# A change to a kernel

A Trainium2 kernel in raw Bass. Each change is traced through the code before it is run; then its result is given, and at the end why.

## The inputs

From the reference program:

~~~python
D_MODEL = 1024
BATCH = 1
SEQ = 1024
DEPTH = 1
N_META = 16
GRID_W = 64
BRANCH_W = D_MODEL // 2
D_MIX = 3 * BRANCH_W
NORM_EPS = 1e-6
NA_HD = 64
NA_HEADS = BRANCH_W // NA_HD
WIN_R = 8
WIN_C = 16
GLA_HEADS = 4
GLA_DV = BRANCH_W // GLA_HEADS
GLA_DK = GLA_DV // 2
GLA_KW = GLA_HEADS * GLA_DK
GLA_LR = 16
GLA_NORMALIZER = 16.0
GLA_CHUNK = 64
GLA_NORM_EPS = 1e-5
RW_N = 64
RW_HEADS = BRANCH_W // RW_N
RW_W_LORA = 64
RW_A_LORA = 64
RW_V_LORA = 32
RW_GN_EPS = 64e-5
CONV_W = 3
NA_COLS = 4 * BRANCH_W
GLA_COLS = 2 * GLA_KW + 2 * BRANCH_W + 2 * GLA_LR
RW_SHIFT_COLS = 3 * BRANCH_W + 2 * RW_W_LORA + 2 * RW_A_LORA
RW_COLS = RW_SHIFT_COLS + BRANCH_W
P_IN = NA_COLS + GLA_COLS + RW_COLS
_first_inputs = first_inputs
_narrow_inputs = first_inputs
DEPTH_2 = 2
N_MIXERS = 2
HEAD_DIM = 64
N_Q_HEADS = D_MODEL // HEAD_DIM
N_KV_HEADS = N_Q_HEADS // 4
GQA_GROUP = N_Q_HEADS // N_KV_HEADS
WINDOW = 128
BLOCK = 128
ROT_DIM = HEAD_DIM // 4
ROPE_THETA = 500000.0
def setup_inputs(seed=0):
    out = dict(first_inputs(seed))
    for name, value in second_inputs(seed + 1).items():
        if name != "x":
            out[name + "_2"] = value
    return out
def setup_inputs(seed=0):
    import zlib
    import numpy as np
    out = dict(_drawn_inputs(seed))
    spreads = {}
    factors = {'attn_sink_2': 64.0, 'lru_b_rgate_2': 55.421, 'lru_b_igate_2': 33.595}
    for name, (base, spread) in spreads.items():
        noise = np.random.default_rng([zlib.crc32(name.encode()), seed]).standard_normal(out[name].shape)
        drawn = base * np.exp(spread * noise) if base else spread * noise
        out[name] = __import__('jax').numpy.asarray(drawn.astype(out[name].dtype))
    for name, factor in factors.items():
        out[name] = (out[name] * factor).astype(out[name].dtype)
    return out
~~~

## The kernel

This version passes the check below. Parts that the changes do not touch are left out, as marked.

~~~python
from contextlib import ExitStack, contextmanager
import numpy as np
import concourse.bass as bass
from concourse import mybir
F32 = mybir.dt.float32
I32 = mybir.dt.int32
U32 = mybir.dt.uint32
ALU = mybir.AluOpType
ACT = mybir.ActivationFunctionType
AX = mybir.AxisListType
P = 128
D = 1024
KD = D // P
SEQ = 1024
META = 16
CH = 64
X0 = CH
M0 = X0 - META
COLS = X0 + SEQ
NT = SEQ // P
NC = SEQ // CH
SPANS = [(M0, 5 * CH + META), (6 * CH, 6 * CH), (12 * CH, 5 * CH)]
SEQ_SPANS = [(X0, 512), (X0 + 512, 512)]
HALVES = [(0, 512), (512, 512)]
BW = 512
NA_COLS, GLA_COLS = 4 * BW, 3 * BW + 32
RW0 = NA_COLS + GLA_COLS
HALF = (slice(0, 64), slice(64, 128))
WIN_R, WIN_C = 8, 16
RPB_R, RPB_C = 2 * WIN_R - 1, 2 * WIN_C - 1
RPB_PAD = CH
NEG = -1e30
RB = 4
# ... lines 34 to 36 left out
NE, FF, CAP = 16, 1024, 128
# ... lines 38 to 42 left out
        self.sem, self.n = sem, 0
    def up(self, by=1):
        self.n += by
        return self.sem, by
    def now(self):
        return self.sem, self.n
# ... lines 49 to 59 left out
    def sb(self, name, shape, dt=F32):
        return self.own(name, shape, dt)
    def sem(self, name):
        t = Tally(self.ctx.enter_context(self.nc.semaphore(f"{name}_{self.number}")))
        self.tallies.append(t)
        return t
# ... lines 66 to 68 left out
        for first in [n for n in numbers if n - 1 not in numbers]:
# ... lines 70 to 79 left out
        st = Stage(k, sb, ctx)
        yield st
        st.restart()
def constants(k, sb):
    gp, done = k.nc.gpsimd, k.constants_done
# ... lines 85 to 90 left out
    def keep_where(ap, cols, base, col, part):
        gp.wait_ge(*done.now())
        gp.affine_select(out=ap, in_=ap, compare_op=ALU.is_ge, fill=0.0, base=base, pattern=[[col, cols]],
                         channel_multiplier=part).then_inc(*done.up())
# ... lines 95 to 99 left out
    for name, sign in (("upto64", 1), ("from64", -1)):
        m = filled(name, CH, 1.0)
        for h in HALF:
            keep_where(m[h, :], CH, 0, sign, -sign)
    m = filled("halves", P, 0.0)
    for h in HALF:
# ... lines 106 to 109 left out
def block_one_norm(k, c, ps, io, hnT, sb):
    nc = k.nc
    with stage(k, sb) as st:
        gcol = st.sb("norm_g_cols", [P, KD])
        xt, dump, stat = ([st.sb(f"{n}{u}", [P, w]) for u in range(4)]
# ... lines 115 to 117 left out
        squared, meaned, rooted, inverted = st.sem("squared"), st.sem("meaned"), st.sem("rooted"), st.sem("inverted")
        scaled, turned, stored = st.sem("scaled"), st.sem("turned"), st.sem("hnT_stored")
        n = NT + 1
        rows = [P] * NT + [META]
        col = [slice(X0 + t * P, X0 + (t + 1) * P) for t in range(NT)] + [slice(M0, X0)]
        src = [io["x"][0, t * P:(t + 1) * P, :] for t in range(NT)] + [io["meta"]]
        def sync(sp):
            sp.dma_start(gcol[:, :], io["norm_g_cols"]).then_inc(*g_in.up(16))
            for i in range(n):
                if i >= 4:
                    sp.wait_ge(turned.sem, i - 3)
                sp.dma_start(xt[i % 4][0:rows[i], :], src[i]).then_inc(*x_in[i % 4].up(16))
        def gpsimd(gp):
            gp.memset(hnT[:, :, 0:M0], 0.0).then_inc(*zeroed.up())
        def scalar(ac):
            for k in range(n + 1):
                if k < n:
                    u, r = k % 4, rows[k]
                    ac.wait_ge(x_in[u].sem, 16 * (k // 4 + 1))
                    ac.activation(dump[u][0:r, :], xt[u][0:r, :], ACT.Square,
                                  accum_out=stat[u][0:r, 0:1]).then_inc(*squared.up())
                if k >= 1:
                    u, r = (k - 1) % 4, rows[k - 1]
                    ac.wait_ge(meaned.sem, k)
                    ac.activation(stat[u][0:r, 0:1], stat[u][0:r, 0:1], ACT.Sqrt).then_inc(*rooted.up())
        def vector(ve):
            ve.wait_ge(g_in.sem, 16)
            ve.wait_ge(zeroed.sem, 1)
            for k in range(n + 2):
                if k < n:
                    u, r = k % 4, rows[k]
                    ve.wait_ge(squared.sem, k + 1)
                    ve.tensor_scalar(stat[u][0:r, 0:1], stat[u][0:r, 0:1], 1.0 / D, 1e-6, ALU.mult,
                                     ALU.add).then_inc(*meaned.up())
                if 1 <= k <= n:
                    u, r = (k - 1) % 4, rows[k - 1]
                    ve.wait_ge(rooted.sem, k)
                    ve.reciprocal(stat[u][0:r, 1:2], stat[u][0:r, 0:1]).then_inc(*inverted.up())
                    ve.wait_ge(*inverted.now())
                    ve.tensor_scalar(xt[u][0:r, :], xt[u][0:r, :], stat[u][0:r, 1:2], None,
                                     ALU.mult).then_inc(*scaled.up())
                if k >= 2:
                    u, r = (k - 2) % 4, rows[k - 2]
                    ve.wait_ge(turned.sem, k - 1)
                    for half in range(2):
                        part = ps[2 * u + half][:, 0:512].rearrange("p (b t) -> p b t", b=4)[:, :, 0:r]
                        g = gcol[:, 4 * half:4 * half + 4].unsqueeze(2).broadcast_to([P, 4, r])
                        ve.tensor_tensor(hnT[:, 4 * half:4 * half + 4, col[k - 2]], part, g,
                                         ALU.mult).then_inc(*stored.up())
        def tensor(pe):
            for i in range(n):
                u, r = i % 4, rows[i]
                pe.wait_ge(scaled.sem, i + 1)
                if i >= 4:
                    pe.wait_ge(stored.sem, 2 * (i - 3))
                for b in range(KD):
                    t = pe.transpose(ps[2 * u + b // 4][:, (b % 4) * P:(b % 4) * P + r],
                                     xt[u][0:r, b * P:(b + 1) * P], c["ident"][0:r, 0:r])
                t.then_inc(*turned.up())
        sync(nc.sync)
        gpsimd(nc.gpsimd)
        scalar(nc.scalar)
        vector(nc.vector)
        tensor(nc.tensor)
def project(pe, ps, w, src, spans, banks, out_rows=P):
    for j, (col, n) in enumerate(spans):
        for d in range(KD):
            m = pe.matmul(ps[banks + j][0:out_rows, 0:n], w[:, d, 0:out_rows], src[:, d, col:col + n], start=d == 0,
                          stop=d == KD - 1)
        yield m
def w_blocks(w):
    return w.rearrange("(k p) c -> p k c", p=P)
@contextmanager
def loop(st, n):
    st.restart()
    with st.nc.Fori(0, n) as i:
        yield i
        st.restart()
# ... lines 196 to 233 stand in the diff
                           [[-1 if e == 0 else 1, CH]], 0)
            gp.wait_ge(*g.now())
            gp.tensor_tensor(edge[:, 0, :], edge[:, 0, :], edge[:, 1, :], ALU.add).then_inc(*g.up())
            gp.wait_ge(*g.now())
# ... lines 238 to 390 stand in the diff
    gp.wait_ge(*done.now())
    for d, at in ((0, 0), (1, CH - 1)):
        gp.memset(keep[:, d, :].rearrange("p (c t) -> p c t", t=CH)[:, :, at:at + 1], 0.0).then_inc(*done.up())
    return keep
def chunk_sums(ve, out, x, keep, d):
    if d == 0:
        return [ve.tensor_tensor_scan(out[:, :], keep[:, 0, :], x[:, :], 0.0, ALU.mult, ALU.add)]
    back = slice(COLS - 1, X0 - 1, -1)
    return [ve.tensor_tensor_scan(out[:, 0:X0], keep[:, 0, 0:X0], x[:, 0:X0], 0.0, ALU.mult, ALU.add),
            ve.tensor_tensor_scan(out[:, back], keep[:, 1, back], x[:, back], 0.0, ALU.mult, ALU.add)]
def chunk_ends(ve, out, e, d):
    x = e[:, :].rearrange("p (c t) -> p c t", t=CH)
    if d == 0:
        return [ve.tensor_copy(out[:, :], x[:, :, CH - 1])]
    return [ve.tensor_copy(out[:, 0:1], x[:, 0:1, CH - 1]), ve.tensor_copy(out[:, 1:], x[:, 1:, 0])]
def by_chunk(ap):
    return ap.rearrange("p (c t) -> p c t", t=CH)
def gla_branch(k, c, ps, io, hnT, mix, sb):
    nc = k.nc
    with stage(k, sb) as st:
        wb = [st.sb(f"w_block{i}", [P, KD, P]) for i in range(4)]
        q, kk = st.sb("gla_q", [P, COLS]), st.sb("gla_k", [P, COLS])
        vT = st.sb("gla_v", [P, NC + 1, 2, CH])
        gd = [st.sb(f"gla_gd{d}", [META, COLS]) for d in range(2)]
        up, upb, upp = st.sb("gla_up", [16, 2, 2 * P]), st.sb("gla_up_bias", [P, 2, 2]), st.sb("gla_up_pair", [16, 2, P])
        ng = st.sb("gla_norm", [P, 1])
        gate, o = st.sb("gla_gate", [P, 2, SEQ]), st.sb("gla_out", [P, 2, SEQ])
        lw, cum, tmp, qe, ke = ([st.sb(f"gla_{n}{d}", [P, COLS]) for d in range(2)]
                                for n in ("log_decay", "sums", "tmp", "qe", "ke"))
        dec = [st.sb(f"gla_dec{d}", [P, NC + 1]) for d in range(2)]
        q2, k2, vc, kt, vt, at, ds = ([st.sb(f"gla_{n}{d}", [P, RB, P]) for d in range(2)]
                                      for n in ("q2", "k2", "vc", "kt", "vt", "at", "ds"))
        S = [st.sb(f"gla_state{d}", [P, RB + 1, P]) for d in range(2)]
        w3, base = w_blocks(io["w_in"][0]), NA_COLS
        both = lambda name: [st.sem(f"{name}{d}") for d in range(2)]
        g, small_in = st.sem("gla_setup"), st.sem("gla_small_in")
        w_in = [st.sem(f"gla_w_in{i}") for i in range(4)]
        projected, copied = st.sem("projected"), st.sem("copied")
        paired, ranked, biased = st.sem("up_paired"), both("low_rank"), both("biased")
        lowered, logged, zeroed, logsig, summed = both("lowered"), both("logged"), both("zeroed"), both("log_sigmoid"), both("summed")
        grown, ended, state0, scaled = both("grown"), both("ended"), both("state_zeroed"), st.sem("scaled")
        sig, gated, ozero = st.sem("sigmoid"), st.sem("gated"), st.sem("out_zeroed")
        vc_done, spread, mixed, masked = both("vc_done"), both("spread"), both("mixed"), both("masked")
        turned, outer, stepped, read, added = both("turn_copied"), both("outer"), both("stepped"), both("read"), both("added")
        squared, totalled, meaned, rooted, chain, normed = (both(n) for n in (
            "squared", "totalled", "meaned", "rooted", "norm_chain", "normed"))
        mix_out = st.sem("mix_out")
        keep = keep_masks(st, nc.gpsimd, g)
        def setup_gpsimd(gp):
            for t in (*q2, *k2):
                gp.memset(t[:, :, :], 0.0).then_inc(*g.up())
            for t in (q, kk, *lw):
                gp.memset(t[:, 0:M0], 0.0).then_inc(*g.up())
            gp.memset(vT[:, 0, :, 0:M0], 0.0).then_inc(*g.up())
        def setup_sync(sp):
            sp.dma_start(up[:, :, :], io["gla_g_up"][0].rearrange("d r c -> r d c")).then_inc(*small_in.up(16))
            sp.dma_start(upb[:, :, :], io["gla_g_b_cols"].rearrange("p (d b) -> p d b", d=2)).then_inc(*small_in.up(16))
            sp.dma_start(ng[:, :], io["gla_norm_g_cols"]).then_inc(*small_in.up(16))
            for d in range(2):
                cols = slice(base + 3 * BW + 16 * d, base + 3 * BW + 16 * d + 16)
                sp.dma_start(wb[d][:, :, 0:16], w3[:, :, cols]).then_inc(*w_in[d].up(16))
            sp.wait_ge(*small_in.now())
        def setup_tensor(pe):
            for d in range(2):
                pe.wait_ge(w_in[d].sem, 16)
                for m in project(pe, ps, wb[d], hnT, SPANS, 3 * d, 16):
                    m.then_inc(*projected.up())
        def setup_scalar(ac):
            for d in range(2):
                for j, (col, n) in enumerate(SPANS):
                    ac.wait_ge(projected.sem, 3 * d + j + 1)
                    ac.activation(gd[d][:, col:col + n], ps[3 * d + j][0:16, 0:n], ACT.Copy).then_inc(*copied.up())
        s0 = slice(M0, COLS)
        def sync(sp, p):
            for j, cols in enumerate((bass.ds(p * P + base, P), bass.ds(p * P + base + 256, P),
                                      bass.ds(p * 256 + base + BW, P), bass.ds(p * 256 + base + BW + P, P))):
                sp.dma_start(wb[j][:, :, :], w3[:, :, cols]).then_inc(*w_in[j].up(16))
            for j, cols in enumerate((bass.ds(p * 256 + base + 2 * BW, P), bass.ds(p * 256 + base + 2 * BW + P, P))):
                sp.wait_ge(projected.sem, 3 * (j + 1))
                sp.dma_start(wb[j][:, :, :], w3[:, :, cols]).then_inc(*w_in[j].up(16))
        def tensor(pe, p):
            pe.wait_ge(paired.sem, 1)
            for j, (col, n) in enumerate(SPANS):
                for d in range(2):
                    if j:
                        pe.wait_ge(biased[d].sem, j)
                    pe.matmul(ps[6 + d][:, 0:n], upp[:, d, :], gd[d][:, col:col + n]).then_inc(*ranked[d].up())
            for b in range(4):
                pe.wait_ge(w_in[b].sem, 16)
                if b >= 2:
                    pe.wait_ge(copied.sem, 3 * (b - 1))
                for m in project(pe, ps, wb[b], hnT, SPANS, 3 * (b % 2)):
                    m.then_inc(*projected.up())
            for b in range(2):
                pe.wait_ge(w_in[b].sem, 32)
                pe.wait_ge(copied.sem, 6 + 4 * (b + 1))
                for m in project(pe, ps, wb[b], hnT, SEQ_SPANS, 3 * b):
                    m.then_inc(*projected.up())
        def scalar(ac, p):
            ac.activation(upp[:, :, :], up[:, :, bass.ds(p * P, P)], ACT.Copy).then_inc(*paired.up())
            for d in range(2):
                ac.wait_ge(lowered[d].sem, 1)
                ac.activation(tmp[d][:, s0], tmp[d][:, s0], ACT.Exp).then_inc(*logged[d].up())
# ... lines 494 to 504 left out
            for h in range(2):
                dst = vT[:, :, :, :].rearrange("p c h t -> p h c t")[:, h]
                for j, (col, n) in enumerate(SPANS):
                    z, first = ps[3 * h + j][:, 0:n], col // CH
                    ac.wait_ge(projected.sem, 6 + 3 * h + j + 1)
                    if col == M0:
                        ac.activation(dst[:, 0, M0:X0], z[:, 0:META], ACT.Copy).then_inc(*copied.up())
                        z, n, first = z[:, META:], n - META, 1
# ... lines 513 to 683 left out
def rwkv_branch(k, c, ps, io, hnT, mix, sb):
    nc = k.nc
    with stage(k, sb) as st:
        PAIRS, GROUPS, FULL = 4, 5, 4
        wb = [st.sb(f"w_block{i}", [P, KD, P]) for i in range(3)]
# ... lines 689 to 691 left out
        gate, bonus, y = full("gate", SEQ), full("bonus", SEQ), full("y", SEQ)
# ... lines 693 to 702 left out
        w3 = w_blocks(io["w_in"][0])
        s0 = slice(M0, COLS)
        g, small_in, small_done = st.sem("rw_setup"), st.sem("rw_small_in"), st.sem("rw_small_done")
        w_in = [st.sem(f"rw_w_in{i}") for i in range(3)]
        projected, copied, mixed_in, ranked, lora, tanhed = (st.sem(n) for n in (
# ... lines 708 to 712 left out
        mixed_k, bonus_in, bonused, bonus_out, sig, gated = (st.sem(n) for n in (
            "mixed_k", "bonus_in", "bonus_summed", "bonus_out", "sigmoid", "gated"))
        scored, masked, p0_first, p0_made, inv_masked, eyed = (st.sem(n) for n in (
# ... lines 716 to 727 left out
        mix_out = st.sem("mix_out")
        class Lane:
            def __init__(self, G):
# ... lines 731 to 738 left out
                part = lambda i: t[:, 4096 + 512 * i:4096 + 512 * i + 2 * n * CH]
# ... lines 740 to 849 left out
        def store(sp, p):
            for i in range(2):
                s = slice(512 * i, 512 * i + 512)
                sp.wait_ge(n_done.sem, 2 * p + i + 1)
                sp.dma_start(mix[p + 8][:, s], y[:, s]).then_inc(*mix_out.up(16))
        def block_tensor(pe, i, banks, spans, parts=None):
            pe.wait_ge(w_in[i % 3].sem, 16 * (i // 3 + 1))
            for j, (col, n) in spans:
                lo, hi = parts or (0, KD)
# ... lines 859 to 887 left out
        def r_tensor(pe, p, j, lo=0, hi=KD):
# ... lines 889 to 930 left out
        def scores_tensor(pe, G, d):
# ... lines 932 to 976 left out
        def v_turn_tensor(pe, G):
            L = Lane(G)
            pe.wait_ge(a_copied.sem, G + 1)
            for i in range(L.n):
                for d in range(2):
                    at = CH * (L.first[d] + i)
# ... lines 983 to 1070 left out
        def chain_tensor(pe, G, i):
# ... lines 1072 to 1079 left out
            at = (i, L.n - 1 - i)
# ... lines 1081 to 1087 left out
        def between_tensor(pe, p):
            G, old, new = GROUPS * p - 1, p > 0, p < PAIRS
# ... lines 1090 to 1195 left out
        def lora_scalar(ac, p):
            bank, (sig0, _, sig1, _) = Lane(GROUPS * p).bank, temps(p)[0]
            for i in range(12):
# ... lines 1199 to 1201 left out
                bias = (w0, a0)[which][:, d, p:p + 1]
# ... lines 1203 to 1318 left out
        def gate_scalar(ac, p):
            if p:
                ac.wait_ge(n_done.sem, 2 * p)
            for i in range(2):
                ac.wait_ge(projected.sem, spans_done(p, 2) + i + 1)
                ac.activation(gate[:, 512 * i:512 * i + 512], Lane(GROUPS * p + 1).bank[i][:, :], ACT.Sigmoid).then_inc(*sig.up())
# ... lines 1325 to 1539 left out
        def gate_vector(ve, p):
            for i in range(2):
                s = slice(512 * i, 512 * i + 512)
                ve.wait_ge(sig.sem, 2 * p + i + 1)
                ve.tensor_tensor(gate[:, s], Lane(GROUPS * p + 1).bank[i][:, :], gate[:, s], ALU.mult).then_inc(*gated.up())
# ... lines 1545 to 1596 left out
def load_out_project(sp, src, blocks, w, wt, xt, src_in, w_in, taken, beside=lambda t: None):
# ... lines 1598 to 1626 left out
        blocks = 12
# ... lines 1628 to 1631 left out
        stat = st.sb("out_stats", [P, 2])
        src_in, w_in = [st.sem(f"mix_in{i}") for i in range(4)], [st.sem(f"out_w_in{i}") for i in range(6)]
        g_in, h_in, used, taken = st.sem("final_g_in"), [st.sem(f"h_in{i}") for i in range(4)], st.sem("multiplied"), st.sem("added")
        squared, meaned, rooted, inverted, scaled = (st.sem(n) for n in (
            "squared", "meaned", "rooted", "inverted", "scaled"))
        def sync(sp):
            def x_tile(t):
                sp.dma_start(xin[t % 4][:, :], io["x"][0, t * P:(t + 1) * P, :]).then_inc(*h_in[t % 4].up(16))
            sp.dma_start(g[:, :], io["final_norm_g"].partition_broadcast(P)).then_inc(*g_in.up(16))
            load_out_project(sp, mix, blocks, io["w_out"][0], wt, xt, src_in, w_in, taken, x_tile)
        def tensor(pe):
            out_products(pe, ps, blocks, wt, xt, src_in, w_in, used, taken)
# ... lines 1644 to 1660 left out
        def scalar(ac):
            for t in range(NT):
                ac.wait_ge(taken.sem, 2 * (t + 1))
                if t:
                    ac.wait_ge(inverted.sem, t)
                ac.activation(dump[:, :], y[:, :], ACT.Square, accum_out=stat[:, 0:1]).then_inc(*squared.up())
                ac.wait_ge(meaned.sem, t + 1)
                ac.activation(stat[:, 0:1], stat[:, 0:1], ACT.Sqrt).then_inc(*rooted.up())
# ... lines 1669 to 1679 left out
    def tensor(pe):
        for i in range(2 * NT):
            t, h = i // 2, i % 2
            if i >= 8:
                pe.wait_ge((odd if h else even).sem, i // 2 - 3)
            for b in range(4):
                m = pe.transpose(ps[i % 8][:, b * P:b * P + P], X[:, t, (4 * h + b) * P:(4 * h + b + 1) * P],
                                 c["ident"][:, :])
            m.then_inc(*turned.up())
        pe.wait_ge(even.sem, NT)
        pe.wait_ge(odd.sem, NT)
    def scalar(ac):
        for i in range(0, 2 * NT, 2):
            ac.wait_ge(turned.sem, i + 1)
            ac.activation(*part(i), ACT.Copy).then_inc(*even.up())
    def vector(ve):
        for i in range(1, 2 * NT, 2):
            ve.wait_ge(turned.sem, i + 1)
            ve.tensor_copy(*part(i)).then_inc(*odd.up())
# ... lines 1699 to 1701 left out
def windowed_attention(k, c, ps, io, X, mix, sb):
    nc = k.nc
    with stage(k, sb) as st:
        HQ, HD, PAIRS = 16, 64, 8
# ... lines 1706 to 1714 left out
        kT, qT = st.sb("ak", [P, 2, SEQ]), st.sb("aq", [P, PAIRS, SEQ])
        vt, oT = st.sb("av", [P, NT, 4 * HD]), xT
        s_sb, pT, stat = ([st.sb(f"a_{n}{u}", shape) for u in range(3)] for n, shape in (
            ("s", [P, 2, 3 * P + 1]), ("pT", [P, 2, 3 * P]), ("st", [P, 8])))
        lst = st.sb("ln_stats", [P, 8])
        w3 = w_blocks(io["attn_w_qkv_2"][0])
        g, small_in, kv_in = st.sem("a_setup"), st.sem("a_small_in"), [st.sem(f"a_w{n}_in") for n in "kv"]
        q_in, o_in, ln_in = [st.sem(f"a_wq_in{i}") for i in range(2)], st.sem("a_wo_in"), st.sem("ln_in")
        vmade, vtaken, projected, raw_copied, turned, cosined, sined, rotated = (st.sem(n) for n in (
            "v_made", "v_taken", "projected", "raw_copied", "rot_turned", "cosined", "sined", "rotated"))
        sunk, scored, chain, maxed, exped, inverted, spread = (st.sem(n) for n in (
            "sink_set", "scored", "chain", "maxed", "exped", "inverted", "spread"))
        p_turned, p_copied, pv, o_taken = (st.sem(n) for n in ("p_turned", "p_copied", "pv", "o_taken"))
# ... lines 1728 to 2000 left out
        wb = [st.sb(f"w_block{i}", [P, KD, P]) for i in range(3)]
# ... lines 2002 to 2012 left out
        w3 = w_blocks(io["lru_w_in_2"][0])
        small_in, zeroed, series, grown = st.sem("l_small_in"), st.sem("l_zeroed"), st.sem("l_series"), st.sem("l_series_exp")
        w_in, wg_in, wo_in, ln_in = [st.sem(f"l_w_in{i}") for i in range(3)], st.sem("l_wg_in"), st.sem("l_wo_in"), st.sem("ln_in")
        projected, raw_copied, convolved, gated_in, gates = (st.sem(n) for n in (
            "projected", "raw_copied", "convolved", "gates_in", "gates"))
        logged, scaled_in, decayed, tanhed, moved, united, rooted, first, scanned = (st.sem(n) for n in (
            "logged", "scaled_in", "decayed", "tanhed", "moved", "united", "rooted", "first", "scanned"))
        gsq, gpoly, gsig, gelu, merged, outed = (st.sem(n) for n in (
            "gelu_squared", "gelu_poly", "gelu_sigmoid", "gelu", "merged", "outed"))
# ... lines 2022 to 2025 left out
        def setup_sync(sp):
            for t, n in ((cw[:, :, :].rearrange("p a b -> p (a b)"), "lru_conv_w_2"), (cb[:, :], "lru_conv_b_2"),
                         (bg[:, 0].rearrange("p a b -> p (a b)"), "lru_b_rgate_2"),
                         (bg[:, 1].rearrange("p a b -> p (a b)"), "lru_b_igate_2"),
                         (lam[:, :, :].rearrange("p a b -> p (a b)"), "lru_lambda_2")):
                sp.dma_start(t, io[n + "_cols"]).then_inc(*small_in.up(16))
# ... lines 2032 to 2332 left out
        at, atf = st.sb("m_top_at", [NE, CAP], U32), st.sb("m_top_at_float", [NE, CAP])
        gates, tokens = st.sb("m_gates", [P, NE]), st.sb("m_tokens", [P, NE], I32)
        stat, aff = [st.sb(f"m_st{i}", [P, 6]) for i in range(NT)], [st.sb(f"m_aff_tile{i}", [P, NE]) for i in range(4)]
        landed = [st.sem(f"slab_landed{i}") for i in range(SLABS)]
        router_in, rows_out = st.sem("router_in"), st.sem("rows_out")
        turned, even, odd, logits, maxed, exped, inverted, affed, aff_turned, aff_taken = (st.sem(n) for n in (
            "turned", "even_copied", "odd_copied", "logits", "maxed", "exped", "inverted", "affed", "aff_turned", "aff_taken"))
# ... lines 2340 to 2342 left out
        used, sig, acted, h_turned, h_even, h_odd, y_even, y_odd = (st.sem(n) for n in (
            "used", "sigmoid", "acted", "h_turned", "h_even", "h_odd", "y_even", "y_odd"))
# ... lines 2345 to 2354 left out
        def sync(sp):
            sp.dma_start(wr[:, :, :], io["moe_w_router_2"][layer].rearrange("(k p) e -> p k e",
                                                                           p=P)).then_inc(*router_in.up(16))
            for e in range(NE):
                for i in range(SLABS):
                    if e:
                        sp.wait_ge(used.sem, SLABS * (e - 1) + i + 1)
                    sp.dma_start(ring[:, i, :, :], slab(e, i)).then_inc(*landed[i].up(16))
# ... lines 2363 to 2612 left out
def phase(nc, k):
    @contextmanager
    def held():
        with ExitStack() as ctx:
            k.phases += 1
            yield lambda name, shape, dt, n=k.phases: ctx.enter_context(nc.sbuf_tensor(f"{name}_{n}", shape, dt))
# ... lines 2619 to 2623 left out
        ps = [ctx.enter_context(nc.psum_tensor(f"bank{i}", [P, 512], F32)) for i in range(8)]
# ... lines 2625 to 2669 left out
def kernel(**inputs):
# ... lines 2671 to 2674 left out
    io = {name: nc.dram_tensor(f"in_{name}", a.shape, mybir.dt.from_np(a.dtype), kind="ExternalInput").ap()
          for name, a in arrays.items()}
    out = nc.dram_tensor("out", (1, SEQ, D), F32, kind="ExternalOutput").ap()
    mix = nc.dram_tensor("mix", (12, P, SEQ), F32, kind="Internal").ap()
# ... lines 2679 to 2681 left out
~~~

## The check

Each version is built for the chip and then run in the instruction-level simulator with its race detector on. The run must end, and the outputs must be finite and agree with the reference within bounds. A version can fail by a data race, a semaphore race, a deadlock, NaN or inf, wrong values, a read of memory that it has not written, or a refusal by the build. The simulator fills memory that was never written with NaN and refuses most reads of bytes that still belong to an earlier tile.

## Change 1, to the kernel above

~~~diff
--- before.py
+++ after.py
@@ -196,38 +196,54 @@
 def attention_branch(k, c, ps, io, hnT, mix, sb):
     nc = k.nc
     with stage(k, sb) as st:
-        NP, NR = BW // P, SEQ // CH
-        wb = [st.sb(f"w_block{i}", [P, KD, P]) for i in range(4)]
-        qT, kT, vT = st.sb("na_q", [P, COLS]), st.sb("na_k", [P, COLS]), st.sb("na_v", [P, COLS])
-        gate = st.sb("na_gate", [P, SEQ])
-        vt, vm = st.sb("na_v_tiles", [P, NC, P]), st.sb("na_v_meta", [META, P])
+        NP, NR, RING = BW // P, SEQ // CH, 4
+        n = NP * NR
+        wb = [st.sb(f"w_block{i}", [P, KD, P]) for i in range(RING)]
+        qT, kT = [st.sb(f"na_q{x}", [P, SEQ]) for x in range(2)], [st.sb(f"na_k{x}", [P, COLS]) for x in range(2)]
+        vT, vt = st.sb("na_v", [P, COLS]), [st.sb(f"na_v_tiles{x}", [P, NC, P]) for x in range(2)]
+        gate = st.sb("na_gate", [P, NP, SEQ])
         bias = st.sb("na_bias", [P, NP * RPB_R, CH])
         away, edge = st.sb("na_outside", [P, CH]), st.sb("na_edge", [P, 2, CH])
-        qbd, s_sb, pT, o_sb, stat = ([st.sb(f"na_{n}{u}", shape) for u in range(4)] for n, shape in (
-            ("q_pair", [P, P]), ("scores", [P, 512 + META]), ("probs_T", [P, 5, P]), ("o", [P, P]), ("stats", [P, 4])))
-        oT = st.sb("na_oT", [P, SEQ])
+        s_sb, pT, stat = ([st.sb(f"na_{name}{u}", shape) for u in range(3)] for name, shape in (
+            ("scores", [P, 512 + META]), ("probs_T", [P, 5, P]), ("stats", [P, 6])))
+        oT = [st.sb(f"na_oT{x}", [P, SEQ]) for x in range(2)]
         w3 = w_blocks(io["w_in"][0])
-        g = st.sem("na_setup")
-        bias_in = st.sem("na_bias_in")
-        w_in = [st.sem(f"na_w_in{i}") for i in range(4)]
-        projected, copied, sig, gated = st.sem("projected"), st.sem("qkv_copied"), st.sem("gate_sigmoid"), st.sem("gated")
+        g, bias_in, biased = st.sem("na_setup"), st.sem("na_bias_in"), st.sem("na_biased")
+        w_in = [st.sem(f"na_w_in{i}") for i in range(RING)]
+        projected, copied, sig, gated = st.sem("projected"), st.sem("copied"), st.sem("gate_sigmoid"), st.sem("gated")
         vturned, vcopied = st.sem("v_turned"), st.sem("v_copied")
-        qpaired, scored, v, maxed, exped = st.sem("q_paired"), st.sem("scored"), st.sem("v_chain"), st.sem("maxed"), st.sem("exped")
-        pturned, pcopied, pmeta, inv = st.sem("p_turned"), st.sem("p_copied"), st.sem("p_meta"), st.sem("inverted")
-        pv, oscaled, oturned, outed = st.sem("pv"), st.sem("o_scaled"), st.sem("o_turned"), st.sem("outed")
+        scored, chain, maxed, exped, inverted, spread = (st.sem(name) for name in (
+            "scored", "chain", "maxed", "exped", "inverted", "spread"))
+        p_turned, p_copied, pm_copied, pv, o_taken, finished = (st.sem(name) for name in (
+            "p_turned", "p_copied", "pm_copied", "pv", "o_taken", "finished"))
         mix_out = st.sem("mix_out")
+        V, K, Q, G = range(4)
+        first_col = (2 * BW, BW, 0, 3 * BW)
+        span_of = (SPANS, SPANS, SEQ_SPANS, SEQ_SPANS)
+        blocks = [(V, 0), (K, 0), (Q, 0), (G, 0), (G, 1), (G, 2)]
+        for p in range(1, NP):
+            blocks += [(V, p), (K, p), (Q, p)]
+        blocks += [(G, NP - 1)]
+        at = {}
+        for b, (kind, p) in enumerate(blocks):
+            at[kind, p] = (b, sum(len(span_of[x]) for x, _ in blocks[:b]))
+        turns_before = lambda s: sum(NP + 1 if False else 4 for p in range(NP) if s >= at[K, p][1] + 1)
+        def bank_of(s):
+            return ps[6 + (s + turns_before(s)) % 2]
+        def turn_bank(p, i):
+            return ps[6 + (at[K, p][1] + 1 + 4 * p + i) % 2]
         def setup_gpsimd(gp):
             def select(ap, fill, base, pattern, part):
                 gp.wait_ge(*g.now())
                 gp.affine_select(out=ap, in_=ap, compare_op=ALU.is_ge, fill=fill, base=base, pattern=pattern,
                                  channel_multiplier=part).then_inc(*g.up())
-            for q in qbd:
-                gp.memset(q[:, :], 0.0).then_inc(*g.up())
             for h in HALF:
+                gp.wait_ge(*g.now())
                 gp.memset(away[h, :], 0.0).then_inc(*g.up())
                 for base, col, q in ((WIN_C // 2, 1, -1), (WIN_C // 2 - 1, -1, 1)):
                     select(away[h, :], NEG, base + (CH - 1) * q, [[col, CH]], -q)
                 for e, (base, q) in enumerate(((WIN_C // 2 - 1, -1), (-(CH - WIN_C // 2), 1))):
+                    gp.wait_ge(*g.now())
                     gp.memset(edge[h, e, :], 1.0).then_inc(*g.up())
                     select(edge[h, e, :], 0.0, base + (CH - 1) * q, [[0, CH]], -q)
                     select(edge[h, e, :], 0.0, (WIN_C - 1) if e == 0 else -(CH - WIN_C),
@@ -238,153 +254,252 @@
             gp.tensor_scalar(edge[:, 0, :], edge[:, 0, :], -1.0, 1.0, ALU.mult, ALU.add).then_inc(*g.up())
             gp.wait_ge(*g.now())
             gp.tensor_tensor(away[:, :], away[:, :], edge[:, 0, :], ALU.mult).then_inc(*g.up())
-            gp.wait_ge(*g.now())
-            gp.wait_ge(bias_in.sem, 16 * 2 * NP)
-            gp.tensor_tensor(bias[:, :, :], bias[:, :, :], away[:, :].unsqueeze(1).broadcast_to([P, NP * RPB_R, CH]),
-                             ALU.add).then_inc(*g.up())
-        def setup_sync(sp):
+        def window(r):
+            first = min(max(r - WIN_R // 2, 0), NC - WIN_R)
+            return first, first - r + WIN_R - 1
+        def load_bias(sp):
             rpb = bass.AP(io["rpb_padded"].tensor, RPB_PAD + WIN_C - 1 - (CH - 1),
                           [[RPB_R * RPB_C, BW // 64], [1, CH], [RPB_C, RPB_R], [1, CH]])
             for h in range(2):
                 for p in range(NP):
                     sp.dma_start(bias[HALF[h], p * RPB_R:(p + 1) * RPB_R, :], rpb[2 * p + h]).then_inc(*bias_in.up(16))
-        def window(r):
-            first = min(max(r - WIN_R // 2, 0), NC - WIN_R)
-            return first, first - r + WIN_R - 1
-        def sync(sp, p):
+        def store(sp, p):
+            if p < NP - 1:
+                sp.wait_ge(o_taken.sem, NR * (p + 1))
+            else:
+                sp.wait_ge(finished.sem, 2)
+            sp.dma_start(mix[p], oT[p % 2][:, :]).then_inc(*mix_out.up(16))
+        def sync(sp):
+            for b, (kind, p) in enumerate(blocks):
+                if b >= RING:
+                    old, q = blocks[b - RING]
+                    sp.wait_ge(projected.sem, at[old, q][1] + len(span_of[old]))
+                sp.dma_start(wb[b % RING][:, :, :], w3[:, :, first_col[kind] + p * P:first_col[kind] + p * P + P]
+                             ).then_inc(*w_in[b % RING].up(16))
+                if b == 3:
+                    load_bias(sp)
+            for p in range(NP):
+                store(sp, p)
+            sp.wait_ge(mix_out.sem, 16 * NP)
+        def span_free(pe, s):
+            for p in range(NP):
+                i = s - at[K, p][1] - 1
+                if 0 <= i < 2:
+                    pe.wait_ge(vcopied.sem, 5 * p + (3, 5)[i])
+                    return
+            if s >= 2:
+                pe.wait_ge(copied.sem, s - 1)
+        def project_tensor(pe, kind, p, lo, hi):
+            b, s = at[kind, p]
+            pe.wait_ge(w_in[b % RING].sem, 16 * (b // RING + 1))
+            for i in range(lo, hi):
+                j, d = i // KD, i % KD
+                col, w = span_of[kind][j]
+                if d == 0:
+                    span_free(pe, s + j)
+                x = pe.matmul(bank_of(s + j)[:, 0:w], wb[b % RING][:, d, :], hnT[:, d, col:col + w], start=d == 0,
+                              stop=d == KD - 1)
+                if d == KD - 1:
+                    x.then_inc(*projected.up())
+        def turn_tensor(pe, p, i):
+            pe.wait_ge(copied.sem, at[V, p][1] + 3)
+            if i < 2:
+                pe.wait_ge(copied.sem, at[K, p][1] + i)
+            else:
+                pe.wait_ge(vcopied.sem, 5 * p + i - 1)
+            for j in range(4 * i, min(4 * i + 4, NC - 1)):
+                x = pe.transpose(turn_bank(p, i)[:, (j % 4) * P:(j % 4 + 1) * P], vT[:, X0 + CH * j:X0 + CH * j + P],
+                                 c["ident"][:, :])
+            if i == 3:
+                x = pe.transpose(turn_bank(p, i)[0:META, 3 * P:], vT[:, M0:X0], c["ident"][:, :])
+            x.then_inc(*vturned.up())
+        def fill_tensor(pe, p, r, part):
+            if p == NP - 1:
+                if part:
+                    project_tensor(pe, G, p, r, r + 1)
+                return
+            lo = 4 * r + 2 * part
+            if lo < 24:
+                project_tensor(pe, V, p + 1, lo, lo + 2)
+            elif lo < 48:
+                project_tensor(pe, K, p + 1, lo - 24, lo - 22)
+                if 30 <= lo < 38:
+                    pass
+            else:
+                project_tensor(pe, Q, p + 1, lo - 48, lo - 46)
+            if lo == 30:
+                for i in range(4):
+                    turn_tensor(pe, p + 1, i)
+        def lane(i):
+            return ps[2 * (i % 3)], ps[2 * (i % 3) + 1]
+        def scores_tensor(pe, i):
+            (a, b), p, r = lane(i), i // NR, i % NR
+            first = X0 + CH * window(r)[0]
+            if r == 0:
+                pe.wait_ge(copied.sem, at[Q, p][1] + 2)
+            if i >= 3:
+                pe.wait_ge(o_taken.sem, i - 2)
+            for h in HALF:
+                pe.matmul(a[h, :], qT[p % 2][h, CH * r:CH * r + CH], kT[p % 2][h, first:first + 512])
+            for h in HALF:
+                x = pe.matmul(b[h, 0:META], qT[p % 2][h, CH * r:CH * r + CH], kT[p % 2][h, M0:X0])
+            x.then_inc(*scored.up())
+        def turn_probs_tensor(pe, i):
+            (a, b), u = lane(i), i % 3
+            pe.wait_ge(spread.sem, i + 1)
             for j in range(4):
-                sp.dma_start(wb[j][:, :, :], w3[:, :, bass.ds(p * P + j * BW, P)]).then_inc(*w_in[j].up(16))
-            sp.wait_ge(outed.sem, 2 * NR)
-            sp.dma_start(mix[p], oT[:, :]).then_inc(*mix_out.up(16))
-            sp.wait_ge(mix_out.sem, 16)
-        def tensor(pe, p):
-            for b in range(3):
-                pe.wait_ge(w_in[b].sem, 16)
-                if b == 2:
-                    pe.wait_ge(copied.sem, 3)
-                for m in project(pe, ps, wb[b], hnT, SPANS, 3 * (b % 2)):
-                    m.then_inc(*projected.up())
-            pe.wait_ge(w_in[3].sem, 16)
-            pe.wait_ge(copied.sem, 6)
-            for m in project(pe, ps, wb[3], hnT, SEQ_SPANS, 3):
-                m.then_inc(*projected.up())
-            pe.wait_ge(copied.sem, 9)
+                pe.transpose(a[:, j * P:(j + 1) * P], s_sb[u][:, j * P:(j + 1) * P], c["ident"][:, :])
+            pe.transpose(b[0:META, P:2 * P], s_sb[u][:, 512:512 + META], c["ident"][:, :]).then_inc(*p_turned.up())
+        def values_tensor(pe, i):
+            (_, b), u, p, r = lane(i), i % 3, i // NR, i % NR
+            first = window(r)[0]
+            pe.wait_ge(p_copied.sem, i + 1)
+            pe.wait_ge(pm_copied.sem, i + 1)
+            for j in range(5):
+                for h in HALF:
+                    if j < 4:
+                        pe.matmul(b[h, 2 * P:2 * P + CH], vt[p % 2][:, first + 2 * j, h], pT[u][:, j, h], start=j == 0, stop=False)
+                    else:
+                        x = pe.matmul(b[h, 2 * P:2 * P + CH], vt[p % 2][0:META, NC - 1, h], pT[u][0:META, 4, h], start=False,
+                                      stop=True)
+            x.then_inc(*pv.up())
+        def tensor(pe):
+            project_tensor(pe, V, 0, 0, 24)
+            project_tensor(pe, K, 0, 0, 8)
             for i in range(4):
-                if i >= 2:
-                    pe.wait_ge(vcopied.sem, i - 1)
-                for j in range(4 * i, min(4 * i + 4, NC - 1)):
-                    m = pe.transpose(ps[6 + i % 2][:, (j % 4) * P:(j % 4 + 1) * P], vT[:, X0 + CH * j:X0 + CH * j + P],
-                                     c["ident"][:, :])
-                m.then_inc(*vturned.up())
-            pe.wait_ge(vcopied.sem, 3)
-            pe.transpose(ps[6][0:META, 0:P], vT[:, M0:X0], c["ident"][:, :]).then_inc(*vturned.up())
-            pe.wait_ge(vcopied.sem, 5)
-            pe.wait_ge(gated.sem, 2)
-            for k in range(NR + 3):
-                if k < NR:
-                    u, first = k % 4, window(k)[0]
-                    pe.wait_ge(qpaired.sem, 2 * (k + 1))
-                    if k >= 4:
-                        pe.wait_ge(outed.sem, 2 * (k - 3))
-                    pe.matmul(ps[2 * u][:, :], qbd[u][:, :], kT[:, X0 + first * CH:X0 + first * CH + 512])
-                    pe.matmul(ps[2 * u + 1][:, 0:META], qbd[u][:, :], kT[:, M0:X0]).then_inc(*scored.up())
-                if 1 <= k <= NR:
-                    u = (k - 1) % 4
-                    pe.wait_ge(exped.sem, k)
-                    for j in range(4):
-                        pe.transpose(ps[2 * u][:, j * P:(j + 1) * P], s_sb[u][:, j * P:(j + 1) * P], c["ident"][:, :])
-                    pe.transpose(ps[2 * u + 1][0:META, 0:P], s_sb[u][:, 512:512 + META],
-                                 c["ident"][:, :]).then_inc(*pturned.up())
-                if 2 <= k <= NR + 1:
-                    u, first = (k - 2) % 4, window(k - 2)[0]
-                    pe.wait_ge(pcopied.sem, k - 1)
-                    pe.wait_ge(pmeta.sem, k - 1)
-                    for j in range(4):
-                        pe.matmul(ps[2 * u + 1][:, P:2 * P], pT[u][:, j, :], vt[:, first + 2 * j, :], start=j == 0,
-                                  stop=False)
-                    pe.matmul(ps[2 * u + 1][:, P:2 * P], pT[u][0:META, 4, :], vm[:, :], start=False,
-                              stop=True).then_inc(*pv.up())
-                if k >= 3:
-                    u = (k - 3) % 4
-                    pe.wait_ge(oscaled.sem, k - 2)
-                    pe.transpose(ps[2 * u + 1][:, 2 * P:3 * P], o_sb[u][:, :], c["ident"][:, :]).then_inc(*oturned.up())
-        def scalar(ac, p):
-            for i, out in enumerate((qT, kT, vT)):
-                for j, (col, n) in enumerate(SPANS):
-                    ac.wait_ge(projected.sem, 3 * i + j + 1)
-                    ac.activation(out[:, col:col + n], ps[3 * (i % 2) + j][:, 0:n], ACT.Copy).then_inc(*copied.up())
+                turn_tensor(pe, 0, i)
+            project_tensor(pe, K, 0, 8, 24)
+            project_tensor(pe, Q, 0, 0, 16)
+            for p in range(NP - 1):
+                project_tensor(pe, G, p, 0, 16)
+            for i in range(n + 3):
+                if i >= 3:
+                    values_tensor(pe, i - 3)
+                if i < n:
+                    fill_tensor(pe, i // NR, i % NR, 0)
+                if 2 <= i < n + 2:
+                    turn_probs_tensor(pe, i - 2)
+                if i < n:
+                    fill_tensor(pe, i // NR, i % NR, 1)
+                    scores_tensor(pe, i)
+        def span_scalar(ac, kind, p, j):
+            s = at[kind, p][1] + j
+            col, w = span_of[kind][j]
+            ac.wait_ge(projected.sem, s + 1)
+            if kind == Q:
+                out = qT[p % 2][:, 512 * j:512 * j + 512].rearrange("p (r c) -> p r c", c=CH)
+                ac.activation(out[:, :, ::-1], bank_of(s)[:, 0:w].rearrange("p (r c) -> p r c", c=CH), ACT.Copy).then_inc(*copied.up())
+            else:
+                out = vT if kind == V else kT[p % 2]
+                ac.activation(out[:, col:col + w], bank_of(s)[:, 0:w], ACT.Copy).then_inc(*copied.up())
+        def turn_scalar(ac, p, i):
+            w = min(4, NC - 1 - 4 * i)
+            ac.wait_ge(vturned.sem, 4 * p + i + 1)
+            ac.activation(vt[p % 2][:, 4 * i:4 * i + w, :], turn_bank(p, i)[:, 0:w * P].rearrange("p (j f) -> p j f", f=P),
+                          ACT.Copy).then_inc(*vcopied.up())
+            if i == 3:
+                ac.activation(vt[p % 2][0:META, NC - 1, :], turn_bank(p, i)[0:META, 3 * P:], ACT.Copy).then_inc(*vcopied.up())
+        def gate_scalar(ac, p):
             for j in range(2):
-                ac.wait_ge(projected.sem, 10 + j)
-                ac.activation(oT[:, 512 * j:512 * j + 512], ps[3 + j][:, :], ACT.Sigmoid).then_inc(*sig.up())
+                s = at[G, p][1] + j
+                ac.wait_ge(projected.sem, s + 1)
+                ac.activation(gate[:, p, 512 * j:512 * j + 512], bank_of(s)[:, :], ACT.Sigmoid).then_inc(*sig.up())
+        def fill_scalar(ac, p, r):
+            if p == NP - 1:
+                return
+            for part in range(2):
+                lo = 4 * r + 2 * part
+                if lo % 8 == 6:
+                    kind = V if lo < 24 else K if lo < 48 else Q
+                    span_scalar(ac, kind, p + 1, (lo - (0, 24, 48)[kind]) // 8)
+                if lo == 30:
+                    for i in range(4):
+                        turn_scalar(ac, p + 1, i)
+        def scalar(ac):
+            for j in range(3):
+                span_scalar(ac, V, 0, j)
+            span_scalar(ac, K, 0, 0)
             for i in range(4):
-                n = min(4, NC - 1 - 4 * i)
-                ac.wait_ge(vturned.sem, i + 1)
-                ac.activation(vt[:, 4 * i:4 * i + n, :], ps[6 + i % 2][:, 0:n * P].rearrange("p (j f) -> p j f", f=P),
-                              ACT.Copy).then_inc(*vcopied.up())
-            ac.wait_ge(vturned.sem, 5)
-            ac.activation(vm[:, :], ps[6][0:META, 0:P], ACT.Copy).then_inc(*vcopied.up())
-            ac.wait_ge(copied.sem, 9)
-            for k in range(-1, NR + 1):
-                if k + 1 < NR:
-                    u, qs = (k + 1) % 4, slice(X0 + (k + 1) * CH, X0 + (k + 2) * CH)
-                    if k + 1 >= 4:
-                        ac.wait_ge(scored.sem, k - 2)
-                    for h in HALF:
-                        ac.activation(qbd[u][h, h][:, ::-1], qT[h, qs], ACT.Copy).then_inc(*qpaired.up())
-                if 0 <= k < NR:
-                    u = k % 4
-                    ac.wait_ge(maxed.sem, k + 1)
-                    ac.activation(s_sb[u][:, :], s_sb[u][:, :], ACT.Exp, bias=stat[u][:, 1:2],
-                                  accum_out=stat[u][:, 2:3]).then_inc(*exped.up())
-                if k >= 1:
-                    u = (k - 1) % 4
-                    ac.wait_ge(pturned.sem, k)
-                    ac.activation(pT[u][:, 0:4, :], ps[2 * u][:, :].rearrange("p (j q) -> p j q", q=P),
-                                  ACT.Copy).then_inc(*pcopied.up())
-        def vector(ve, p):
-            scale = CH ** -0.5
+                turn_scalar(ac, 0, i)
+            for j in range(1, 3):
+                span_scalar(ac, K, 0, j)
+            for j in range(2):
+                span_scalar(ac, Q, 0, j)
+            for p in range(NP - 1):
+                gate_scalar(ac, p)
+            for i in range(n + 2):
+                if 2 <= i < n + 2:
+                    u = (i - 2) % 3
+                    ac.wait_ge(p_turned.sem, i - 1)
+                    ac.activation(pT[u][:, 0:4, :], lane(i - 2)[0][:, :].rearrange("p (j q) -> p j q", q=P),
+                                  ACT.Copy).then_inc(*p_copied.up())
+                if i < n:
+                    u = i % 3
+                    fill_scalar(ac, i // NR, i % NR)
+                    ac.wait_ge(maxed.sem, i + 1)
+                    ac.activation(s_sb[u][:, :], s_sb[u][:, :], ACT.Exp, bias=stat[u][:, 2:3],
+                                  accum_out=stat[u][:, 3:4]).then_inc(*exped.up())
+            gate_scalar(ac, NP - 1)
+        def gate_vector(ve, p):
             for j in range(2):
                 s = slice(512 * j, 512 * j + 512)
-                ve.wait_ge(sig.sem, j + 1)
-                ve.tensor_tensor(gate[:, s], ps[3 + j][:, :], oT[:, s], ALU.mult).then_inc(*gated.up())
-            ve.wait_ge(gated.sem, 2)
-            for k in range(NR + 3):
-                if k < NR:
-                    u, dr0 = k % 4, window(k)[1]
-                    ve.wait_ge(scored.sem, k + 1)
-                    ve.scalar_tensor_tensor(
-                        s_sb[u][:, 0:512].rearrange("p (r c) -> p r c", c=CH),
-                        ps[2 * u][:, :].rearrange("p (r c) -> p r c", c=CH), scale,
-                        bias[:, bass.ds(p * RPB_R + dr0, WIN_R), :], ALU.mult, ALU.add).then_inc(*v.up())
-                    ve.tensor_scalar(s_sb[u][:, 512:], ps[2 * u + 1][:, 0:META], scale, None, ALU.mult).then_inc(*v.up())
-                    ve.wait_ge(*v.now())
-                    ve.tensor_reduce(stat[u][:, 0:1], s_sb[u][:, :], AX.X, ALU.max).then_inc(*v.up())
-                    ve.wait_ge(*v.now())
-                    ve.tensor_scalar(stat[u][:, 1:2], stat[u][:, 0:1], -1.0, None, ALU.mult).then_inc(*maxed.up())
-                if 1 <= k <= NR:
-                    u = (k - 1) % 4
-                    ve.wait_ge(pturned.sem, k)
-                    ve.tensor_copy(pT[u][0:META, 4, :], ps[2 * u + 1][0:META, 0:P]).then_inc(*pmeta.up())
-                    ve.reciprocal(stat[u][:, 3:4], stat[u][:, 2:3]).then_inc(*inv.up())
-                if 2 <= k <= NR + 1:
-                    u = (k - 2) % 4
-                    ve.wait_ge(pv.sem, k - 1)
-                    ve.wait_ge(inv.sem, k - 1)
-                    ve.tensor_scalar(o_sb[u][:, :], ps[2 * u + 1][:, P:2 * P], stat[u][:, 3:4], None,
-                                     ALU.mult).then_inc(*oscaled.up())
-                if k >= 3:
-                    u, os = (k - 3) % 4, slice((k - 3) * CH, (k - 2) * CH)
-                    ve.wait_ge(oturned.sem, k - 2)
-                    for h in HALF:
-                        ve.tensor_tensor(oT[h, os], ps[2 * u + 1][h, 2 * P + h.start:2 * P + h.stop][:, ::-1], gate[h, os],
-                                         ALU.mult).then_inc(*outed.up())
+                ve.wait_ge(sig.sem, 2 * p + j + 1)
+                ve.tensor_tensor(gate[:, p, s], bank_of(at[G, p][1] + j)[:, :], gate[:, p, s], ALU.mult).then_inc(*copied.up())
+        def vector(ve):
+            scale = CH ** -0.5
+            ve.wait_ge(bias_in.sem, 16 * 2 * NP)
+            ve.wait_ge(g.sem, g.n)
+            ve.scalar_tensor_tensor(bias[:, :, :], bias[:, :, :], 1.0 / scale,
+                                    away[:, :].unsqueeze(1).broadcast_to([P, NP * RPB_R, CH]), ALU.mult,
+                                    ALU.add).then_inc(*biased.up())
+            for p in range(NP - 1):
+                gate_vector(ve, p)
+            ve.wait_ge(*biased.now())
+            for i in range(n + 3):
+                if i >= 3:
+                    (_, b), p, r = lane(i - 3), (i - 3) // NR, (i - 3) % NR
+                    ve.wait_ge(pv.sem, i - 2)
+                    if p >= 2 and r == 0:
+                        ve.wait_ge(mix_out.sem, 16 * (p - 1))
+                    out, o = oT[p % 2][:, CH * r:CH * r + CH], b[:, 2 * P:2 * P + CH][:, ::-1]
+                    if p < NP - 1:
+                        ve.tensor_tensor(out, o, gate[:, p, CH * r:CH * r + CH], ALU.mult).then_inc(*o_taken.up())
+                    else:
+                        ve.tensor_copy(out, o).then_inc(*o_taken.up())
+                if 1 <= i <= n:
+                    u = (i - 1) % 3
+                    ve.wait_ge(exped.sem, i)
+                    ve.reciprocal(stat[u][:, 4:5], stat[u][:, 3:4]).then_inc(*inverted.up())
+                    ve.wait_ge(*inverted.now())
+                    ve.tensor_scalar(s_sb[u][:, :], s_sb[u][:, :], stat[u][:, 4:5], None, ALU.mult).then_inc(*spread.up())
+                if 2 <= i < n + 2:
+                    u = (i - 2) % 3
+                    ve.wait_ge(p_turned.sem, i - 1)
+                    ve.tensor_copy(pT[u][0:META, 4, :], lane(i - 2)[1][0:META, P:2 * P]).then_inc(*pm_copied.up())
+                if i < n:
+                    (a, b), u, p, dr0 = lane(i), i % 3, i // NR, window(i % NR)[1]
+                    ve.wait_ge(scored.sem, i + 1)
+                    ve.tensor_scalar(s_sb[u][:, 512:], b[:, 0:META], scale, None, ALU.mult).then_inc(*chain.up())
+                    ve.wait_ge(*chain.now())
+                    ve.tensor_reduce(stat[u][:, 0:1], s_sb[u][:, 512:], AX.X, ALU.max).then_inc(*chain.up())
+                    ve.wait_ge(*chain.now())
+                    ve.tensor_tensor_reduce(
+                        s_sb[u][:, 0:512].rearrange("p (r c) -> p r c", c=CH), a[:, :].rearrange("p (r c) -> p r c", c=CH),
+                        bias[:, p * RPB_R + dr0:p * RPB_R + dr0 + WIN_R, :], scale, stat[u][:, 0:1], ALU.add, ALU.max,
+                        stat[u][:, 1:2]).then_inc(*chain.up())
+                    ve.wait_ge(*chain.now())
+                    ve.tensor_scalar(stat[u][:, 2:3], stat[u][:, 1:2], -1.0, None, ALU.mult).then_inc(*maxed.up())
+            gate_vector(ve, NP - 1)
+            ve.wait_ge(*o_taken.now())
+            for j in range(2):
+                s = slice(512 * j, 512 * j + 512)
+                ve.wait_ge(*copied.now())
+                ve.tensor_tensor(oT[(NP - 1) % 2][:, s], oT[(NP - 1) % 2][:, s], gate[:, NP - 1, s], ALU.mult).then_inc(*finished.up())
         setup_gpsimd(nc.gpsimd)
-        setup_sync(nc.sync)
-        with loop(st, NP) as p:
-            sync(nc.sync, p)
-            tensor(nc.tensor, p)
-            scalar(nc.scalar, p)
-            vector(nc.vector, p)
+        sync(nc.sync)
+        tensor(nc.tensor)
+        scalar(nc.scalar)
+        vector(nc.vector)
 def keep_masks(st, gp, done):
     keep = st.sb("keep", [P, 2, COLS])
     gp.memset(keep[:, :, :], 1.0).then_inc(*done.up())
~~~

### Trace

1. The diff by hunk.
 - Allocation: `wb` becomes a ring of 4. `qT`, `kT`, `vt` and `oT` become pairs. `gate` grows to `[P, NP, SEQ]`. `qbd`, `o_sb` and `vm` go, and lanes drop from 4 to 3.
 - Block table: 16 weight blocks, `at`, `bank_of`, `turn_bank` (banks 6 and 7).
 - GpSimd setup: waits before memsets; the bias add moves to Vector.
 - Sync: all weight loads, then four stores without a wait between them.
 - Tensor, scalar, vector: a software pipeline of `n` = 64 rows with projections as fill, on `copied`, `projected`, `vcopied`, `scored`, `spread`, `p_turned`, `p_copied`, `pm_copied`, `pv`, `o_taken`, `finished`, `mix_out`.
 - The dynamic `loop` and its restarts go.

2. Space. Per-partition bytes: `wb` 16384, `qT` 8192, `kT` 8704, `vT` 4352, `vt` 16384, `gate` 16384, `bias` 15360, away and edge 768, scores 6336, probs 7680, stats 72, `oT` 8192, about 108.8 KB. `hnT` adds 34816. That is far below 208 KiB, unless large allocations are hidden.

3. Block table. Span starts are V0 0, K0 3, Q0 6, G0 8, G1 10, G2 12, V1 14, K1 17, Q1 20, V2 22, K2 25, Q2 28, V3 30, K3 33, Q3 36, G3 38. `turns_before` is a multiple of 4, so the bank is 6 + s%2. `turn_bank(0, i)` is 6 + (4+i)%2: 6, 7, 6, 7. For p=1 it is 6 + (22+i)%2, the same.

4. Are the shared banks safe? Turn 0 of p=0 takes bank 6, last used by span 2, and waits `copied` 3. Turn 1 takes bank 7, used by span 3, and waits `copied` 4. Turns 2 and 3 wait `vcopied` 1 and 2. Span 4 (bank 6) waits `vcopied` 3, span 5 (bank 7) waits 5, which covers both copies of turn 3. Elsewhere span s waits `copied` ≥ s-1, so span s-2 has been read. For p=1 the turn sits at `lo == 30`, after K1's first span, and the `vcopied` counts shift by 5. Closed.

5. `copied` is incremented by Scalar (V, K, Q) and by Vector (G). Can they swap? Counts 1 to 8 are Scalar's. Vector's 9 to 14 follow `sig`, issued after those. Scalar's count 15 (span 14) sits in `fill_scalar` at i=1, after `ac.wait_ge(maxed.sem, 1)` at i=0, and Vector issues that `maxed` after all six gate products on its FIFO queue. At the end, 39 and 40 follow `sig` 7 and 8. So `copied` is ordered.

6. The fill schedule. `lo` = 4r + 2·part runs 0 to 62: V 24, K 24, Q 16 matmuls. Scalar copies at `lo` 6, 14, 22, 30, 38, 46, 54, 62, exactly each span's end. Scores at i=16 wait `copied` 22, given by Scalar at i=15. In the last pair, G3 takes 16 matmuls in 16 rows. This closes.

7. Does the pipeline deadlock? At i, Tensor runs values(i-3), needing `p_copied` and `pm_copied` from iteration i-1. It then turns i-2, needing `spread` i-1 from Vector's iteration i-1, and scores i, needing `o_taken` i-2. Vector gives that first in iteration i, from the `pv` Tensor has just issued. Scalar's exp(i) needs `maxed` i+1, after `scored` i+1. At i=3 the numbers are 1, 1, 2 and 1; at i=66 only values(63) remains. Sync blocks on block 15 until `projected` 30 (i=31), well before the store that Vector needs at i=35. No cycle.

8. Lane buffers. Rewriting `s_sb[u]` at i follows `p_turned` i-1, so the transpose of i-3 has read it. Writing `pT[u]` for i-2 follows Tensor's turn i-2, issued after values(i-3), so values(i-5) is over. Matmuls start and complete in program order, as the Trainium skill's TensorE page states. Bank `b` is read by Vector only before `spread`, `pm_copied` or `o_taken`, which Tensor waits for. `vt[1]` is filled at i=7 and read from i=19, with `vcopied` 10 waited for in span 19. These close.

9. Operands and values. Scores use K=64 with output halves `a[h]`, different quadrants of the bank. The accumulation groups of the two halves of `b[h, 256:320]` also lie in different quadrants, so `start` does not clear the other's bits. Queries are reversed on the copy to `qT` and undone by `[:, ::-1]` on `b`. Bias is 8·bias + away, then the sum with the score scaled by 1/8 (if the scale multiplies the sum), agreeing with the old formula. The meta maximum seeds the reduction. `vt` slots 0 to 14 are tiles, slot 15 the meta rows. No wrong value appears.

10. `oT` and the stores. `store(0)` reads `oT[0]` after `o_taken` 16, `store(1)` reads `oT[1]` after `o_taken` 32, both `.then_inc(*mix_out.up(16))`, and sync has no wait on `mix_out` until `sp.wait_ge(mix_out.sem, 16 * NP)`. Vector reuses `oT[0]` for p=2, r=0, at i=35, behind `ve.wait_ge(mix_out.sem, 16 * (p - 1))`, that is 16. Is the 16 certainly store(0)'s? The 32nd `o_taken` is Vector's at i=34, one trip before the wait. From then on store(1) may be issued, with nothing requiring store(0) to be complete.

11. Following it: the two stores can be in flight together on one semaphore. The Trainium skill's DMA page says that completion is not FIFO per issuing engine, and that a wait for 16·(k+1) can be met by a mixture of two DMAs' increments sharing a semaphore. So `mix_out` ≥ 16 may be met partly by store(1), while store(0) still reads `oT[0]` and Vector overwrites it. The same occurs at p=3: wait 32, while store(2) is gated only by `o_taken` 48, given at i=50, and the wait stands at i=51. Other DMA waits avoid this: `w_in` has one semaphore per slot, a slot's next load following the earlier use, and `bias_in` is waited for at its full total.

12. Does timing hide it? Store(0) can start near i=31, store(1) near i=34, so the first would probably finish first and the values come out right. That is no ordering: the wait can be met by different increments. A detector that treats one queue's stores as completing in order would let it through.

13. Ranking. Banks, lanes, counts and values close. The one fault found is the partial wait on `mix_out` with two stores outstanding; its ambiguous increments come before the `oT` overwrite that follows from them. The forecast is a semaphore race at Vector's `mix_out` wait, with some doubt over how strictly same-queue stores are judged.

Verdict before the run: it fails with a semaphore race (chance of passing: 36 in 100).

### Result

The version failed with a semaphore race.

~~~text
SemaphoreRace: DVE (I-3423) waits for semaphore $143 mix_out_3 >= 16, which can be met by SP (I-433) (incremented it to 16) and also by SP (I-435) (incremented it to 32): on hardware the wait may pass after either.
~~~

## Trying a fix

Steps 10 and 11 found this: DVE I-3423 is Vector's wait for `mix_out_3` >= 16; SP I-433 and I-435 are likely stores 0 and 1. A repair must order each store behind the earlier one's completion; one wait in `store` also covers Vector's wait for 32.

~~~diff
--- before.py
+++ after.py
@@ -265,4 +265,6 @@
                     sp.dma_start(bias[HALF[h], p * RPB_R:(p + 1) * RPB_R, :], rpb[2 * p + h]).then_inc(*bias_in.up(16))
         def store(sp, p):
+            if p:
+                sp.wait_ge(mix_out.sem, 16 * p)
             if p < NP - 1:
                 sp.wait_ge(o_taken.sem, NR * (p + 1))
~~~

Store p now starts after `mix_out` has reached 16·p, so later increments follow those that Vector counts, at 16 and at 32. All weight loads are issued before `store(0)`, and a store's completion depends on nothing later, so no cycle appears. No count or space changes. The remaining risk is a fault that the first hid, such as `copied`, raised by two engines, or the scaling inside `tensor_tensor_reduce`. Chance of passing: 82 in 100.

The patched version passed the check.

The pass confirms that the `mix_out` race is gone and the check found no second fault behind it; the patched version was not run on a chip. The patch adds more order than needed: store(1) now waits for store(0) though their buffers differ, which gives up their overlap. "A repair must order each store behind the earlier one's completion" is false: a semaphore per `oT` buffer would do, since the stores of one buffer are ordered through Vector's waits.

## Why change 1 failed

The rule is in the message and in the Trainium skill's DMA page: two DMAs in flight that share a semaphore can fill each other's count. The old kernel had one `oT`, with `sp.wait_ge(mix_out.sem, 16)` after each store.

By the page a chip could be harmed: Vector could overwrite `oT[0]` while an engine still reads it (not run).

The trace in hindsight. Steps 10 and 11 decided it.

Step 1 is false in "four stores without a wait between them": each waits, `o_taken` at 16, 32 or 48, or `finished` at 2; only a wait on `mix_out` is missing. Step 10 has it right.

The doubt of steps 12 and 13, whether same-queue stores count as ordered, is settled for this wait: the checker does not order the increments of these two stores. Step 12's remark that store(0) would probably finish first is a guess. Step 9 leaves open whether the scale multiplies the sum; the patched version keeps that line and passed, so values there agreed.

To carry over. When a change lets several DMAs that share a semaphore be outstanding, check each partial wait on that semaphore: unless the later DMA is ordered after that wait or after the increments that it counts, its own increments can meet the count. Here a semaphore for each `oT` buffer does it, and so does completing the earlier store first.
